# A change to a kernel

A Trainium2 kernel in Tile. Each change is traced through the code before it is run; then its result is given, and at the end why.

## The inputs

From the reference program:

~~~python
D_MODEL = 1024
BATCH = 1
SEQ = 1024
DEPTH = 1
CHUNK = 64
MIX_WIDTH = D_MODEL
POOL_WIDTH = D_MODEL // 2
POOL_GROUPS = 4
POOL_GROUP_DIM = POOL_WIDTH // POOL_GROUPS
POOL_WINDOWS = (2, 4, 8, 16)
GDN_WIDTH = MIX_WIDTH - POOL_WIDTH
GDN_HEADS = 4
GDN_HEAD_DIM = GDN_WIDTH // GDN_HEADS
CONV_WIDTH = 4
D_FF = 4 * D_MODEL
EPS = 1e-6
IN_WIDTH = POOL_WIDTH + 4 * GDN_WIDTH + 2 * GDN_HEADS
kernel_name = "hybrid_pool_gdn_trunk"
_drawn_inputs = setup_inputs
def setup_inputs(seed: int = 0) -> dict:
    key = jax.random.key(seed)
    ks = jax.random.split(key, 16)
    nrm = jax.random.normal
    H, Dh = GDN_HEADS, GDN_HEAD_DIM
    x = nrm(ks[0], (BATCH, SEQ, D_MODEL), jnp.float32)
    norm_mix = 1.0 + 0.02 * nrm(ks[1], (DEPTH, D_MODEL), jnp.float32)
    w_in = nrm(ks[2], (DEPTH, D_MODEL, IN_WIDTH), jnp.float32) * D_MODEL ** -0.5
    conv_w = nrm(ks[3], (DEPTH, CONV_WIDTH, 3 * GDN_WIDTH), jnp.float32) * CONV_WIDTH ** -0.5
    w_pool = nrm(ks[4], (DEPTH, POOL_GROUPS, POOL_GROUP_DIM, POOL_GROUP_DIM), jnp.float32) * POOL_GROUP_DIM ** -0.5
    pool_scale = 1.0 + 0.1 * nrm(ks[5], (DEPTH, POOL_WIDTH), jnp.float32)
    a_log = jnp.log(jax.random.uniform(ks[6], (DEPTH, H), jnp.float32, 1.0, 16.0))
    dt = jnp.exp(jax.random.uniform(ks[7], (DEPTH, H), jnp.float32, math.log(1e-3), math.log(1e-1)))
    dt_bias = dt + jnp.log(-jnp.expm1(-dt))
    gdn_norm = 1.0 + 0.02 * nrm(ks[8], (DEPTH, Dh), jnp.float32)
    w_out = nrm(ks[9], (DEPTH, MIX_WIDTH, D_MODEL), jnp.float32) * MIX_WIDTH ** -0.5
    norm_mlp = 1.0 + 0.02 * nrm(ks[10], (DEPTH, D_MODEL), jnp.float32)
    w_up = nrm(ks[11], (DEPTH, D_MODEL, D_FF), jnp.float32) * D_MODEL ** -0.5
    w_down = nrm(ks[12], (DEPTH, D_FF, D_MODEL), jnp.float32) * D_FF ** -0.5
    norm_final = 1.0 + 0.02 * nrm(ks[13], (D_MODEL,), jnp.float32)
    return {"x": x, "norm_mix": norm_mix, "w_in": w_in, "conv_w": conv_w, "w_pool": w_pool,
            "pool_scale": pool_scale, "a_log": a_log, "dt_bias": dt_bias, "gdn_norm": gdn_norm,
            "w_out": w_out, "norm_mlp": norm_mlp, "w_up": w_up, "w_down": w_down,
            "norm_final": norm_final}
def setup_inputs(seed=0):
    import zlib
    import numpy as np
    out = dict(_drawn_inputs(seed))
    spreads = {}
    factors = {'norm_mix': 3.284,
     'gdn_norm': 20.044,
     'norm_mlp': 11.431,
     'norm_final': 20.313,
     'pool_scale': 2.874}
    for name, (base, spread) in spreads.items():
        noise = np.random.default_rng([zlib.crc32(name.encode()), seed]).standard_normal(out[name].shape)
        drawn = base * np.exp(spread * noise) if base else spread * noise
        out[name] = __import__('jax').numpy.asarray(drawn.astype(out[name].dtype))
    for name, factor in factors.items():
        out[name] = (out[name] * factor).astype(out[name].dtype)
    return out
~~~

## The kernel

This version passes the check below. Parts that the changes do not touch are left out, as marked.

~~~python
from contextlib import ExitStack
import concourse.bass as bass
import concourse.tile as tile
from concourse import mybir
from concourse._compat import with_exitstack
F32 = mybir.dt.float32
F32R = mybir.dt.float32r
F16 = mybir.dt.float16
AF = mybir.ActivationFunctionType
ALU = mybir.AluOpType
PSUM = bass.MemoryType.PSUM
P = 128
D = 1024
S = 1024
FF = 4096
KT = D // P
NT = S // P
NH = 4
HALF = 512
CH = HALF // P
EPS = 1e-6
@with_exitstack
def hybrid_trunk(ctx, tc, x, norm_mix, w_in, conv_w, w_pool, pool_scale, a_log, dt_bias,
                 gdn_norm, w_out, norm_mlp, w_up, w_down, norm_final, out):
    nc = tc.nc
    V, A, G, T = nc.vector, nc.scalar, nc.gpsimd, nc.tensor
    class Clocked:
        now = 0.0
        def matmul(self, out, lhsT, rhs, start, stop, goes_on=False):
            n = 1
            for d in rhs.shape[1:]:
                n *= d
            rate = {F16: n, F32R: n if n >= 256 else 4 * n}.get(rhs.dtype, 4 * max(n, P))
            self.now += rate / 2400
            T0.matmul(out, lhsT, rhs, start=start, stop=stop, skip_group_check=goes_on)
        def transpose(self, out, in_, identity):
            self.now += 2 * P / 2400
            T0.transpose(out, in_, identity)
# ... lines 39 to 42 left out
    def opened(**kw):
        c = tc.tile_pool(**kw)
        return c, c.__enter__()
    def close(c):
        c.__exit__(None, None, None)
    const = ctx.enter_context(tc.tile_pool(name="const", bufs=1))
    ws = ctx.enter_context(tc.tile_pool(name="ws", bufs=2))
    big = ctx.enter_context(tc.tile_pool(name="big", bufs=9))
    psa = ctx.enter_context(tc.tile_pool(name="psa", bufs=2, space=PSUM))
    def acc_bank():
        return psa.tile([P, HALF], F32, name="acc", tag="acc")
    def big_tile(nm, shape, dt=F32):
        return big.tile([P] + shape, dt, name=nm, tag="big")
    xin = {}
    def load_x(i):
        xin[i] = []
        for j in range(2):
            t = big_tile("xin", [2, D])
            for e in range(2):
                r0 = (CH * i + 2 * j + e) * P
                nc.sync.dma_start(out=t[:, e, :], in_=x2[r0:r0 + P, :])
            xin[i].append(t)
    ident = const.tile([P, P], F32, name="ident")
    G.memset(ident, 1.0)
    G.affine_select(ident, ident, pattern=[[-1, P]], compare_op=ALU.is_equal, fill=0.0, base=0, channel_multiplier=1)
    mhalf = const.tile([P, 4], F32, name="mhalf")
# ... lines 69 to 73 left out
    def turned(nm, *srcs):
        n = sum(src.shape[0] for src in srcs)
        rows = cvp.tile([n, P], F32, name=f"r{nm}", tag="cy")
        r0 = 0
        for src in srcs:
            nc.sync.dma_start(out=rows[r0:r0 + src.shape[0]], in_=src)
            r0 += src.shape[0]
        return rows, const.tile([P, n], F32, name=nm)
    def turn_rows(rows, cols):
        n = cols.shape[-1]
        pc = work_bank()
        T.transpose(pc[:, :n], rows, ident[:n, :n])
        A.copy(cols, pc[:, :n])
    def work_bank():
        return psg.tile([P, HALF], F32, name="bank", tag="bank")
# ... lines 89 to 92 left out
    def split_w(src, shape, eng, hp=None, ht="wh", lt="wl", bufs=5, rp=None, rbufs=3):
        raw = (rp or ws).tile(shape, F32, name="raw", tag="raw", bufs=rbufs)
        last["load"] = nc.sync.dma_start(out=raw, in_=src)
        hp = hp or ws
        hi = hp.tile(shape, F32R, name=ht, tag=ht, bufs=bufs)
        lo = hp.tile(shape, F32R, name=lt, tag=lt, bufs=bufs)
        A.copy(hi, raw)
        eng.tensor_tensor(lo, raw, hi.bitcast(F32), op=ALU.subtract)
        return hi, lo
    def mm3(acc, wh, wl, mh, ml, first, last, goes_on=False):
        T.matmul(acc, wh, mh, first, False, goes_on)
        T.matmul(acc, wh, ml, False, False, goes_on)
        T.matmul(acc, wl, mh, False, last, goes_on)
    def mm3_steps(acc, wh, wl, mh, ml, first, last):
        T.matmul(acc, wh, mh, start=first, stop=False)
        yield
        T.matmul(acc, wh, ml, start=False, stop=False)
        yield
        T.matmul(acc, wl, mh, start=False, stop=last)
        yield
    def rsqrt(s):
        n = s.shape[-1]
        last["rsqrt"] = G.tensor_tensor(s, s, mhalf[:, :n], op=ALU.pow)
    def rms_rstd(src, junk, st):
        A.activation(junk, src, AF.Square, accum_out=st)
        V.tensor_scalar(st, st, 1.0 / D, EPS, op0=ALU.mult, op1=ALU.add)
        rsqrt(st)
    def rms_tokens(src, xn):
        st = ws.tile([P, 1], F32, name="st", tag="st", bufs=4)
        rms_rstd(src, xn, st)
        V.tensor_scalar(xn, src, st, None, op0=ALU.mult)
    def turn(xs, k, pt, js=range(4)):
        for j in js:
            T.transpose(pt[:, j * P:(j + 1) * P], xs[j][:, k * P:(k + 1) * P], ident)
    def weigh(pt, k, hi, lo, nw):
        A.activation(hi, pt, AF.Copy, scale=nw[:, k:k + 1])
        last["lo"] = V.scalar_tensor_tensor(lo, pt, nw[:, k:k + 1], hi, op0=ALU.mult, op1=ALU.subtract)
    def u_part(i, q):
        return [upp.tile([P, 4, HALF], F32R, name=f"u{m}{i}", tag=f"u{m}", bufs=2) for m in "hl"]
    def norm_u(i):
        xs = []
        for j in range(2):
            xn = big_tile("xn", [2, D])
            for e in range(2):
                rms_tokens(xin[i][j][:, e, :], xn[:, e, :])
                xs.append(xn[:, e, :])
        return xs
# ... lines 140 to 146 left out
        th, tl = u_part(0, q)
# ... lines 148 to 151 left out
    wv = w_in2.rearrange("(k p) c -> p k c", p=P)
    def in_weights(col, eng):
        return [split_w(wv[:, 2 * b:2 * b + 2, col:col + 256], [P, 2, 256], eng) for b in range(4)]
    first_weights = in_weights(512 + 512, G)
# ... lines 156 to 161 left out
    pscale, gnorm, nmlp = cols[:, 48:52], const.tile([P, 1], F32, name="gnorm"), cols[:, 53:61]
    alog_b = const.tile([P, NH], F32, name="alog_b")
    dtb_b = const.tile([P, NH], F32, name="dtb_b")
    nc.sync.dma_start(out=alog_b, in_=a_log.broadcast_to([P, NH]))
    nc.sync.dma_start(out=dtb_b, in_=dt_bias.broadcast_to([P, NH]))
    wab_r = gp.tile([P, KT, 8], F32, name="wab_r")
    nc.sync.dma_start(out=wab_r, in_=w_in2[:, 2560:2568].rearrange("(k p) c -> p k c", p=P))
    wab = gp.tile([P, KT, 16], F32R, name="wab")
# ... lines 170 to 173 left out
    low_t = cvp.tile([P, P], F32, name="low_t", tag="cy")
    G.memset(low_t, 1.0)
    G.affine_select(low_t, low_t, pattern=[[-1, P]], compare_op=ALU.is_gt, fill=0.0, base=0, channel_multiplier=1)
    u_r = gp.tile([P, P], F32R, name="u_r")
    V.tensor_copy(u_r, low_t)
    ones_f = cvp.tile([P, P], F32, name="ones_f", tag="cy")
    G.memset(ones_f, 1.0)
    ones_r = gp.tile([P, P], F32R, name="ones_r")
    V.tensor_copy(ones_r, ones_f)
    ones_c = gp.tile([P, 1], F32, name="ones_c")
    G.memset(ones_c, 1.0)
    ident_h = gp.tile([P, P], F16, name="ident_h")
    V.tensor_copy(ident_h, ident)
    upto = gp.tile([P, P], F32, name="upto")
    V.tensor_tensor(upto, ones_f, low_t, op=ALU.subtract)
    upto_r = gp.tile([P, P], F32R, name="upto_r")
    V.tensor_copy(upto_r, upto)
    lev = []
    for l in range(7):
        b = 1 << l
        m = gp.tile([P, P], F16, name=f"lev{l}")
# ... lines 195 to 198 left out
        G.affine_select(m3, m3, pattern=[[-2 * b, nb], [0, 2 * b]], compare_op=ALU.is_ge, fill=0.0, base=0,
                        channel_multiplier=1)
        G.affine_select(m3, m3, pattern=[[2 * b, nb], [0, 2 * b]], compare_op=ALU.is_gt, fill=0.0, base=b,
                        channel_multiplier=-1)
        lev.append(m)
    cnt_i = gp.tile([P, 16], mybir.dt.int32, name="cnt_i")
    G.iota(cnt_i, pattern=[[1, 16]], base=1, channel_multiplier=0)
    rcnt = gp.tile([P, 16], F32, name="rcnt")
    V.tensor_copy(rcnt, cnt_i)
    V.reciprocal(rcnt, rcnt)
    chalo = gp.tile([P, 12, 3], F32, name="chalo")
    phalo = gp.tile([P, NH, 16], F32, name="phalo")
    ready.close()
    flags, strands = {}, []
    def done(name, after=0.0):
        flags[name] = T.now + after
    def start(g):
        strands.append([g, T.now])
# ... lines 217 to 230 left out
    def run(dense):
        for r in dense:
            until = T.now + (r if isinstance(r, float) else 0.0)
            while T.now < until or isinstance(r, str) and not flags.get(r, T.now + 1) <= T.now:
                if not advance():
                    T.now += 0.1
            while advance():
                pass
    def finish():
        while strands:
            if not advance():
                T.now += 0.1
    sm = [P, CH, NH]
    def gates(i, hi, lo, res):
        def small(nm, dt=F32, keep=False):
            return gp.tile(sm, dt, name=f"{nm}{i}" if keep else nm, tag=f"{nm}{i}" if keep else nm)
# ... lines 247 to 250 left out
        abT = cvp.tile([16, HALF], F32, name="abT", tag="cy")
# ... lines 252 to 256 left out
        ab2 = gp.tile([P, CH, 16], F32, name="ab2", tag="ab2")
        A.copy(ab2, pa[:, :CH * 16].rearrange("p (c e) -> p c e", e=16))
        ab = gp.tile([P, CH, 8], F32, name="ab", tag="ab")
# ... lines 260 to 265 left out
        V.tensor_tensor(gs, ga, gs, op=ALU.max)
        A.activation(ge, gs, AF.Exp, scale=-1.0)
        V.tensor_scalar(gu, ge, 1.0, None, op0=ALU.add)
        V.tensor_scalar(gs, gu, -1.0, None, op0=ALU.add)
        V.tensor_tensor(gs, ge, gs, op=ALU.subtract)
        V.reciprocal(gr, gu)
        V.tensor_tensor(gs, gs, gr, op=ALU.mult)
        A.activation(gu, gu, AF.Ln)
        V.tensor_tensor(gu, gu, gs, op=ALU.add)
        V.tensor_scalar(ga, ga, 0.0, None, op0=ALU.max)
        V.tensor_tensor(ga, ga, gu, op=ALU.add)
        V.tensor_tensor(ga, ga, alog_b.unsqueeze(1).broadcast_to(sm), op=ALU.mult)
        V.tensor_copy(g_hi, ga)
        V.tensor_tensor(g_lo, ga, g_hi, op=ALU.subtract)
        A.activation(ge, ab[:, :, 4:8], AF.Exp, scale=-1.0)
        V.tensor_scalar(ge, ge, 1.0, None, op0=ALU.add)
# ... lines 282 to 289 left out
        V.tensor_tensor(kds, kds, beta, op=ALU.mult)
# ... lines 291 to 295 left out
    def conv_silu(i, acc, t, dst):
        cr = cvp.tile([P, 3 + HALF], F32, name="cr", tag="cr")
# ... lines 298 to 304 left out
        cy = cvp.tile([P, HALF], F32, name="cy", tag="cy")
        tap = [cols[:, e * 12 + t:e * 12 + t + 1] for e in range(4)]
        A.activation(cy, acc, AF.Copy, scale=tap[3])
        for e in range(3):
            V.scalar_tensor_tensor(cy, cr[:, e:e + HALF], tap[e], cy, op0=ALU.mult, op1=ALU.add)
        A.activation(dst, cy, AF.Tanh, scale=0.5)
        V.scalar_tensor_tensor(dst, dst, 1.0, cy, op0=ALU.add, op1=ALU.mult)
    def pool_group(i, acc, g, dst):
        w = 2 << g
        W = 16 + HALF
        pr = cvp.tile([P, W], F32, name="pr", tag="cr")
        if i == 0:
            V.memset(pr[:, 0:16], 0.0)
        else:
            V.tensor_copy(pr[:, 0:16], phalo[:, g, :])
        A.copy(pr[:, 16:], acc)
        if i == 0:
            V.tensor_copy(phalo[:, g, :], pr[:, HALF:HALF + 16])
        cur, n = pr, 1
        while n < w:
            nxt = cvp.tile([P, W], F32, name="nxt", tag="cy")
# ... lines 326 to 329 left out
        if i == 0:
            hd = gp.tile([P, 16], F32, name="hd", tag="gr")
            V.tensor_scalar(hd, rcnt, 1.0 / w, None, op0=ALU.max)
            V.tensor_tensor(hd, hd, cur[:, 16:32], op=ALU.mult)
            V.tensor_tensor(pr[:, 16:32], hd, pr[:, 16:32], op=ALU.subtract)
            o = 32
        V.scalar_tensor_tensor(pr[:, o:], cur[:, o:], 1.0 / w, pr[:, o:], op0=ALU.mult, op1=ALU.subtract)
        wr = cvp.tile([P, P], F32, name="wr", tag="wr", bufs=1)
        nc.sync.dma_start(out=wr, in_=w_pool[0, g])
        wgh = cvp.tile([P, P], F32R, name="wgh", tag="wgh", bufs=1)
        wgl = cvp.tile([P, P], F32R, name="wgl", tag="wgl", bufs=1)
        V.tensor_copy(wgh, wr)
        V.tensor_tensor(wgl, wr, wgh, op=ALU.subtract)
        ph = cvp.tile([P, HALF], F32R, name="ph", tag="ph", bufs=1)
        pl = cvp.tile([P, HALF], F32R, name="pl", tag="pl", bufs=1)
        A.copy(ph, pr[:, 16:])
        V.tensor_tensor(pl, pr[:, 16:], ph, op=ALU.subtract)
        yield 8.0 + g
        pp = work_bank()
        mm3(pp, wgh, wgl, ph, pl, True, True)
        A.activation(dst, pp, AF.Copy, scale=pscale[:, g:g + 1])
        done(f"p{i}{g}", 1.5)
    qT, kT, vT, zT, pT = {}, {}, {}, {}, {}
    COL = {"q": (512, qT), "k": (1024, kT), "v": (1536, vT), "z": (2048, zT), "p": (0, pT)}
    def project(i, what, eng, between=None):
        c0, dst = COL[what]
        hi, lo = u[i]
        dst[i] = big_tile(f"{what}T", [NH, HALF])
        for j in range(2):
            if j and between:
                yield from between()
            col = c0 + 256 * j
            wt = first_weights if i == 0 and what == "k" and j == 0 else in_weights(col, eng)
            acc = [acc_bank(), acc_bank()]
            for q in range(2):
                if i == 1 and what == "k" and j == 0:
                    yield f"u1{q}"
                for t in range(2):
                    for k in range(4 * q, 4 * q + 4):
                        wh, wl = (m[:, k % 2, t * P:(t + 1) * P] for m in wt[k // 2])
                        yield from mm3_steps(acc[t], wh, wl, hi[k], lo[k], k == 0, k == KT - 1)
                    if q == 0:
                        continue
                    h = 2 * j + t
                    d = dst[i][:, h, :]
                    if what == "p":
                        start(pool_group(i, acc[t], h, d))
                    elif what == "z":
                        A.activation(d, acc[t], AF.Tanh, scale=0.5)
                        V.scalar_tensor_tensor(d, d, 1.0, acc[t], op0=ALU.add, op1=ALU.mult)
                    else:
                        conv_silu(i, acc[t], "qkv".index(what) * 4 + h, d)
                if i == 0 and what == "p" and j == 1:
                    done(f"u0{q}")
        done(f"{what}{i}", 6.0)
    SLACK = 2.0
    KHOP = 8.0
    gts = {}
    hs = [P, NH, P]
    def bc(m):
        return m.unsqueeze(1).broadcast_to(hs)
    def bcol(m):
        return m.unsqueeze(2).broadcast_to(hs)
    def flat(m):
        return m.rearrange("p h c -> p (h c)")
    def gt(nm, bufs=1, dt=F32, shape=hs, tag=None):
        return gp.tile(shape, dt, name=nm, tag=tag or nm, bufs=bufs)
    def bank():
        return work_bank().rearrange("p (h c) -> p h c", h=NH)
    def mm(acc, lhsT, rhs, start=True, stop=True):
        for h in range(NH):
            T.matmul(acc[:, h, :], lhsT[:, h, :], rhs[:, h, :], start=start, stop=stop)
    def tr(acc, src):
        for h in range(NH):
            T.transpose(acc[:, h, :], src[:, h, :], ident)
    def squares(src, acc):
        junk = gt("junk", dt=F16, shape=[P, P])
        for h in range(NH):
            A.activation(junk, src[:, h, :], AF.Square, accum_out=acc[:, h:h + 1])
    def of_half(m, c):
        return m[c // CH][:, :, (c % CH) * P:(c % CH + 1) * P]
    def prepare(c, r):
        g_hi, g_lo, beta, kds, egl, eg, neg = (m[:, c % CH, :] for m in gts[c // CH])
        rh, rl = gt("rh", dt=F32R), gt("rl", dt=F32R)
        for dst, gg in ((rh, g_hi), (rl, g_lo)):
            for h in range(NH):
                A.activation(dst[:, h, :], upto, AF.Copy, scale=gg[:, h:h + 1].bitcast(F32))
        yield 2.0 * SLACK
        pd, pk = bank(), bank()
# ... lines 419 to 423 left out
        G.tensor_tensor(dec, dec, bc(upto), op=ALU.mult)
        ds = gt("ds", tag="rh")
        G.tensor_tensor(ds, dec, bc(ident), op=ALU.subtract)
        rk = gt("rk", 2, shape=[P, NH])
        squares(pk, rk)
# ... lines 429 to 431 left out
        V.tensor_tensor(kn, pk, bcol(rk), op=ALU.mult)
# ... lines 433 to 435 left out
        knT = gt("knT", 2)
        A.copy(knT, pn)
        kd = gt("kd", 2)
        G.tensor_tensor(kd, kn, bcol(kds), op=ALU.mult)
# ... lines 440 to 446 left out
        V.tensor_copy(m1, m)
        G.tensor_tensor(m2, m, m1, op=ALU.subtract)
        V.tensor_tensor(m1, m1, bc(ident_h), op=ALU.add)
        r.update(m1=m1, m2=m2, kd=kd, egl=egl, beta=beta, knT=knT, dec=dec, eg=eg, neg=neg)
        done(f"prepared{c}", 2.5 * SLACK)
    def query(c, r):
# ... lines 453 to 455 left out
        yield 1.0 * SLACK
        pa, ps = bank(), work_bank()
        mm(pa, r["knT"], qc)
        for h in range(NH):
            T.matmul(ps[:, h:h + 1], sq[:, h, :], ones_c, start=True, stop=True)
        at = gt("at", 2)
# ... lines 462 to 468 left out
    def invert(c, r):
# ... lines 470 to 472 left out
        V.tensor_tensor(b0, m1, bc(lev[0]), op=ALU.mult)
        V.tensor_tensor(tt, b0, bc(ident_h), op=ALU.add)
        yield 1.0 * SLACK
        pt = bank()
        for h in range(NH):
            T.matmul(pt[:, h, :], tt[:, h, :], ident_h, start=True, stop=True)
        A.copy(t, pt)
        yield 0.9 * SLACK
        for l in range(1, 7):
# ... lines 482 to 487 left out
            yield 1.0 * SLACK
            pt, ptt = bank(), bank()
            mm(pt, tt, xx)
            mm(ptt, xx, tt)
            t, tt = gt("t", 3, F16), gt("tt", 3, F16)
            A.copy(t, pt)
            A.copy(tt, ptt)
            if l < 6:
                yield 1.0 * SLACK
        r.update(t=t, tt=tt)
        done(f"inverted{c}", 1.0 * SLACK)
    def correct(c, r):
# ... lines 500 to 504 left out
        ee = gt("ee", dt=F16)
        V.tensor_tensor(ee, bc(ident), pe, op=ALU.subtract)
        yield 1.0 * SLACK
        p1 = bank()
        mm(p1, ee, tt)
        hh = gt("hh", dt=F16)
        V.tensor_tensor(hh, p1, tt, op=ALU.add)
        yield 1.0 * SLACK
        yield f"scan{c - 1}" if c else "v0"
        if c == CH:
            yield "v1"
# ... lines 516 to 519 left out
        V.tensor_tensor(ti, p2, tt, op=ALU.add)
        v = gt("v")
        A.activation(v, pv, AF.Copy, scale=0.5)
        r.update(v=v, ti=ti)
        done(f"corrected{c}", 1.0 * SLACK)
    state = [None]
    def scan(c, r):
        old = state[0]
        w = r["v"]
        if old is not None:
            pw = bank()
            mm(pw, r["knT"], old)
# ... lines 532 to 536 left out
        py = bank()
        mm(py, r["ti"], w)
        y = gt("y")
        A.copy(y, py)
        yield 1.0 * SLACK
        if c < NT - 1:
# ... lines 543 to 545 left out
            if old is None:
                V.tensor_copy(new, pst)
            else:
                for h in range(NH):
                    V.scalar_tensor_tensor(new[:, h, :], old[:, h, :], r["egl"][:, h:h + 1], pst[:, h, :], op0=ALU.mult,
# ... lines 551 to 553 left out
        mm(po, r["at"], y)
        if old is not None:
            pq, on = bank(), gt("on", tag="w")
            mm(pq, of_half(qT, c), old)
            A.copy(on, po)
            for h in range(NH):
                V.scalar_tensor_tensor(on[:, h, :], pq[:, h, :], r["eg"][:, h:h + 1], on[:, h, :], op0=ALU.mult,
# ... lines 561 to 565 left out
        rsqrt(so)
        on = po if old is not None else gt("on", tag="w")
        V.tensor_tensor(on, po, bcol(so), op=ALU.mult)
        done(f"scan{c}", 1.0)
        yield 4.0 * SLACK
        pt = bank()
        tr(pt, on)
        A.activation(of_half(qT, c), pt, AF.Copy, scale=gnorm)
        done(f"o{c}", 1.5)
    made = [{} for _ in range(NT)]
    def prepares():
        for c in range(NT):
            if c % CH == 0:
                yield f"k{c // CH}"
                yield f"gates{c // CH}"
            if c:
                yield f"queried{c - 1}"
            if c > 1:
                yield f"scan{c - 2}"
            yield from prepare(c, made[c])
    def queries():
        for c in range(NT):
            yield f"prepared{c}"
            if c % CH == 0:
                yield f"q{c // CH}"
            yield from query(c, made[c])
    def inverts():
        for c in range(NT):
            yield f"prepared{c}"
            yield from invert(c, made[c])
    def corrects():
        for c in range(NT):
            yield f"inverted{c}"
            yield from correct(c, made[c])
    def scans():
        for c in range(NT):
            yield f"corrected{c}"
            yield f"queried{c}"
            yield from scan(c, made[c])
    def second_u(xs):
        for q in range(2):
            yield f"u0{q}"
            th, tl = u_part(1, q)
            for k in range(4):
                pt = work_bank()
                turn(xs, 4 * q + k, pt)
                weigh(pt, 4 * q + k, th[:, k, :], tl[:, k, :], nmix)
                u[1][0].append(th[:, k, :])
                u[1][1].append(tl[:, k, :])
                yield 0.5
            done(f"u1{q}", 1.0)
    wov = w_out2.rearrange("(k p) n -> p k n", p=P)
    ht, pools = [], {}
    def load_h(i):
        for j in range(2):
            t = big_tile("h", [2, D])
            for e in range(2):
                r0 = (CH * i + 2 * j + e) * P
                nc.sync.dma_start(out=t[:, e, :], in_=x2[r0:r0 + P, :])
            ht.extend([t[:, 0, :], t[:, 1, :]])
    def wout_weights(n, ks):
        return [split_w(wov[:, k, n * HALF:(n + 1) * HALF], [P, HALF], V,
                        *((pools["wo"], "woh", "wol", 4) if k >= 4 else ())) for k in ks]
    def gate_out(t):
        i, cs = t // CH, (t % CH) * P
        o = qT[i][:, :, cs:cs + P]
        G.tensor_tensor(o, o, zT[i][:, :, cs:cs + P], op=ALU.mult)
    def out_split(t):
        i, cs = t // CH, (t % CH) * P
        mh = pools["mo"].tile([P, KT, P], F32R, name="mh", tag="mh")
        ml = pools["mo"].tile([P, KT, P], F32R, name="ml", tag="ml")
        for o, src in ((0, pT), (4, qT)):
            A.copy(mh[:, o:o + 4, :], src[i][:, :, cs:cs + P])
            V.tensor_tensor(ml[:, o:o + 4, :], src[i][:, :, cs:cs + P], mh[:, o:o + 4, :], op=ALU.subtract)
        return mh, ml
    def out_proj(t, n, wt, bank, parts=None):
        mh, ml = parts or out_split(t)
        acc = bank()
        for k in range(KT):
            wh, wl = wt[k]
            yield from mm3_steps(acc, mh[:, k, :], ml[:, k, :], wh, wl, k == 0, k == KT - 1)
        hsl = ht[t][:, n * HALF:(n + 1) * HALF]
        V.tensor_tensor(hsl, acc, hsl, op=ALU.add)
    def gated(ts):
        for t in ts:
            yield f"o{t}"
            gate_out(t)
            yield 1.0
            done(f"g{t}", 0.5)
    wt = {}
    def late_cols():
        yield 4.0
        turn_rows(rows, cols)
        V.tensor_scalar(gnorm, cols[:, 52:53], 0.5, None, op0=ALU.mult)
    def conv_done():
        for g in range(NH):
            yield f"p1{g}"
        close(cvc)
        pools["moc"], pools["mo"] = opened(name="mo", bufs=2, side="right")
        start(gated(range(CH)))
    def dense():
# ... lines 667 to 685 left out
        wt[0] = wout_weights(0, range(4))
        close(upc)
        pools["woc"], pools["wo"] = opened(name="wo", bufs=2)
        wt[0] += wout_weights(0, range(4, KT))
        load_h(0)
        for n in range(2):
            if n:
                wt[1] = wout_weights(1, range(KT))
            for t in range(CH):
                if not n:
                    yield f"g{t}"
                yield from out_proj(t, n, wt[n], acc_bank, parts)
                parts = None
        load_h(1)
        start(gated(range(CH, NT - 1)))
        for t in range(CH, NT - 1):
            yield f"g{t}"
            yield from out_proj(t, 1, wt[1], acc_bank)
    def norm_v(i, j):
        xn = big_tile("xn2", [2, D])
        for e in range(2):
            rms_tokens(ht[CH * i + 2 * j + e], xn[:, e, :])
        return [xn[:, 0, :], xn[:, 1, :]]
    run(dense())
    xs = norm_v(0, 0) + norm_v(0, 1)
    finish()
    gate_out(NT - 1)
    close(pools["moc"])
    close(gpc)
    pools["moc"], pools["mo"] = opened(name="mo2", bufs=2)
    parts = out_split(NT - 1)
    TH, TL = {}, {}
    u2c, u2p = opened(name="u2", bufs=1, side="right", reuse_waits="tile")
    ub = [P, 4, HALF]
    for i in (1, 2):
        TH[i], TL[i] = (u2p.tile(ub, F32R, name=f"t{m}{i}") for m in "hl")
    R = {21: u2p.tile(ub, F32, name="r21", tag="r21"), 11: big_tile("r11", [4, HALF])}
    w2c, w2p = opened(name="w2", bufs=4, side="right", reuse_waits="tile")
    def whole(g):
        for _ in g:
            pass
    def turn_first(xs):
        for k in range(KT):
            pt = acc_bank() if k < 2 else work_bank()
            turn(xs, k, pt)
            i, j = (1, k) if k < 4 else (2, k - 4)
            weigh(pt, k, TH[i][:, j, :], TL[i][:, j, :], nmlp)
            A.activation(R[11 if k < 4 else 21][:, j, :], pt, AF.Copy, scale=nmlp[:, k:k + 1])
    turn_first(xs)
    whole(out_proj(NT - 1, 1, wt[1], acc_bank, parts))
    wt[0] = [split_w(wov[:, k, :HALF], [P, HALF], V, *((w2p, "w2h", "w2l", 4, w2p, 6) if k >= 4 else (None, "wh", "wl", 5)))
             for k in range(KT)]
    whole(out_proj(4, 0, wt[0], work_bank))
    whole(out_proj(5, 0, wt[0], work_bank))
    ys = norm_v(1, 0)
    whole(out_proj(6, 0, wt[0], work_bank))
    whole(out_proj(7, 0, wt[0], work_bank))
    ys += norm_v(1, 1)
    close(pools["moc"])
    close(pools["woc"])
    close(w2c)
    u3c, u3p = opened(name="u3", bufs=1, side="right", reuse_waits="tile")
    u3 = lambda nm, dt: u3p.tile(ub, dt, name=nm, tag="u3", bufs=6)
    R[12], R[2] = (u3(f"r{n}", F32) for n in (12, 2))
    cpc, cp = opened(name="cp", bufs=9, reuse_waits="tile")
    hdp = ctx.enter_context(tc.tile_pool(name="hd", bufs=1, space=bass.MemoryType.DRAM))
    NPAIR = FF // 256
    NS = NPAIR // 2
    hd = [{i: hdp.tile([P, 2, HALF], F32, name=f"hd{s}_{i}") for i in range(1, 8)} for s in range(NS)]
    wuv = w_up2.rearrange("(k p) f -> p k f", p=P)
    def c_tile(nm):
        return cp.tile([P, HALF], F32, name=nm, tag="c")
    def turn_second(ys):
        R[22] = [c_tile("r22") for _ in range(4)]
        def block(r, j):
            return R[22][j] if r == 22 else R[r][:, j, :]
        for k in range(KT):
            pt = acc_bank() if k < 2 else work_bank()
            turn(ys, k, pt)
            j = k % 4
            A.activation(block(12 if k < 4 else 22, j), pt, AF.Copy, scale=nmlp[:, k:k + 1])
            if k < 4:
                V.tensor_tensor(R[11][:, j, :], R[12][:, j, :], R[11][:, j, :], op=ALU.subtract)
            else:
                V.tensor_tensor(R[2][:, j, :], R[22][j], R[11][:, j, :], op=ALU.subtract)
                G.tensor_tensor(R[12][:, j, :], R[22][j], R[12][:, j, :], op=ALU.subtract)
                G.tensor_tensor(R[21][:, j, :], R[21][:, j, :], R[2][:, j, :], op=ALU.subtract)
        for i, r in ((6, 2), (7, 12), (5, 11), (4, 21), (3, 22)):
            TH[i] = (big_tile(f"th{i}", [4, HALF], F32R) if i in (5, 4) else
                     u2p.tile(ub, F32R, name="th3", tag="r21") if i == 3 else u3(f"th{i}", F32R))
            TL[i] = big_tile("tl3", [4, HALF], F32R) if i == 3 else u3(f"tl{i}", F32R)
            for j in range(4):
                A.copy(TH[i][:, j, :], block(r, j))
                V.tensor_tensor(TL[i][:, j, :], block(r, j), TH[i][:, j, :].bitcast(F32), op=ALU.subtract)
    def split(src, shape, hp, ht, lt, bufs):
        hi = hp.tile(shape, F32R, name=ht, tag=ht, bufs=bufs)
        lo = hp.tile(shape, F32R, name=lt, tag=lt, bufs=bufs)
        A.copy(hi, src)
        V.tensor_tensor(lo, src, hi.bitcast(F32), op=ALU.subtract)
        return hi, lo
    raws, tmp, made2 = {}, {}, set()
    def up_load(p):
        raws[p] = big_tile("wu", [KT, 256])
        nc.sync.dma_start(out=raws[p], in_=wuv[:, :, p * 256:(p + 1) * 256])
    def up_ready(p, i):
        r = raws[p]
        a11, a12, a21, a22 = r[:, :4, :P], r[:, 4:, :P], r[:, :4, P:], r[:, 4:, P:]
        if i == 1:
            G.tensor_tensor(a21, a21, a22, op=ALU.add)
        if i == 6:
            G.tensor_tensor(a11, a21, a11, op=ALU.subtract)
        src = {1: a11, 2: a12, 3: a12, 4: a22, 5: a21, 6: a11, 7: a11}[i]
        if i == 7:
            G.tensor_tensor(a11, a22, a11, op=ALU.subtract)
        out = split(src, [P, 4, P], ws, "wh", "wl", 5)
        made2.add((p, i))
        if i in (2, 6) and {(p, 2), (p, 6)} <= made2:
            G.tensor_tensor(a12, a12, a11, op=ALU.subtract)
        return out
    def keep(p, i, t):
        nc.sync.dma_start(out=hd[p // 2][i][:, p % 2, :], in_=t)
    def hidden(src, dst):
        A.activation(dst, src, AF.Relu)
        A.activation(dst, dst, AF.Square)
    def combine(p):
        m = tmp.pop(p)
        h11, h21, h22, h12 = m["h11"], m["p1"], m["u3"], m["u2"]
        s1, s2, s4 = c_tile("s1"), c_tile("s2"), c_tile("s4")
        V.tensor_tensor(s1, h12, h22, op=ALU.add)
        keep(p, 5, s1)
        V.tensor_tensor(s2, s1, h11, op=ALU.subtract)
        keep(p, 6, s2)
        V.tensor_tensor(h12, h11, h12, op=ALU.subtract)
        keep(p, 7, h12)
        V.tensor_tensor(s4, h21, s2, op=ALU.subtract)
        keep(p, 3, s4)
    def up_product(p, i, w):
        m = tmp.setdefault(p, {})
        if i in (1, 6, 5):
            m[{1: "a", 6: "b", 5: "c"}[i]] = work_bank()
        acc = m[{1: "a", 2: "a", 6: "b", 7: "b", 4: "b", 5: "c", 3: "c"}[i]]
        for j in range(4):
            mm3(acc, w[0][:, j, :], w[1][:, j, :], TH[i][:, j, :], TL[i][:, j, :], i in (1, 6, 5) and j == 0, j == 3,
                i not in (1, 6, 5))
        if i == 1:
            m["p1"] = c_tile("p1")
            A.copy(m["p1"], acc)
        elif i == 2:
            m["h11"] = c_tile("h11")
            hidden(acc, m["h11"])
            keep(p, 1, m["h11"])
        elif i == 6:
            m["u2"] = ws.tile([P, HALF], F32, name="u2", tag="raw", bufs=3)
            V.tensor_tensor(m["u2"], acc, m["p1"], op=ALU.add)
        elif i == 7:
            m["u3"] = c_tile("u3") if p == 1 else ws.tile([P, HALF], F32, name="u3", tag="raw", bufs=3)
            V.tensor_tensor(m["u3"], acc, m["p1"], op=ALU.add)
        elif i == 5:
            V.tensor_tensor(m["u3"], acc, m["u3"], op=ALU.add)
            hidden(m["u3"], m["u3"])
            keep(p, 4, m["u3"])
        elif i == 4:
            V.tensor_tensor(m["p1"], acc, m["p1"], op=ALU.add)
            hidden(m["p1"], m["p1"])
            keep(p, 2, m["p1"])
        else:
            V.tensor_tensor(m["u2"], acc, m["u2"], op=ALU.add)
            hidden(m["u2"], m["u2"])
            combine(p)
    order = [(0, 1), (1, 1), (0, 2), (1, 2), "turn"]
    order += [(0, 6), (1, 6), (0, 7), (1, 7), (0, 5), (1, 5), (0, 4), (1, 4), (0, 3), (1, 3)]
    for p in range(2, NPAIR):
        order += [(p, i) for i in (1, 6, 2, 7, 5, 4, 3)]
    LEAD = 2
    first = {}
    for n, e in enumerate(order):
        if e != "turn" and e[0] not in first:
            first[e[0]] = n
    ready = {}
    todo = [e for e in order if e != "turn"]
    loaded = done_n = 0
    def get_ready(upto):
        nonlocal done_n, loaded
        while done_n < min(upto, len(todo)):
            p, i = todo[done_n]
            while loaded <= min(p + 1, NPAIR - 1):
                up_load(loaded)
                loaded += 1
            ready[(p, i)] = up_ready(p, i)
            done_n += 1
    used = 0
    for e in order:
        if e == "turn":
            turn_second(ys)
            continue
        get_ready(used + 1 + LEAD)
        up_product(*e, ready.pop(e))
        used += 1
    close(cpc)
    close(u3c)
    close(u2c)
    wrc, wr = opened(name="wr", bufs=4, side="right", reuse_waits="tile")
    xrc, xr = opened(name="xr", bufs=4, side="right", reuse_waits="tile")
    nfc, nf = opened(name="nf", bufs=1, side="right", reuse_waits="tile")
    spc, sp = opened(name="sp", bufs=3, side="right", reuse_waits="tile")
    w2c, w2 = opened(name="wr2", bufs=4, reuse_waits="tile")
    pair2 = [P, 2, HALF]
    nfin = nf.tile([P, D], F32, name="nfin")
    wdv = w_down2.rearrange("(s q e p) n -> s e p q n", s=NS, q=2, e=2)
    LOADS = {1: (11,), 2: (21,), 6: (22,), 5: (12, 11), 7: (22, 12), 3: (22,), 4: (21,)}
    kept, raw_x, raw_w = [], {}, {}
    def down_load(i, s):
        w = raw_w[(i, s)] = []
        for n, blk in enumerate(LOADS[i]):
            t = (wr if n == 0 else w2).tile(pair2, F32, name="w", tag="w")
            e, c = blk // 10 - 1, blk % 10 - 1
            nc.sync.dma_start(out=t, in_=wdv[s][e][:, :, c * HALF:(c + 1) * HALF])
            w.append(t)
        x = raw_x[(i, s)] = xr.tile(pair2, F32, name="x", tag="x")
        nc.sync.dma_start(out=x, in_=hd[s][i])
    def down_ready(i, s):
        x, w = raw_x.pop((i, s)), raw_w.pop((i, s))
        t = w[0]
        if i == 5:
            if s % 2 == 0:
                kept.append(big_tile("kept", [4, HALF]))
            t = kept[s // 2][:, 2 * (s % 2):2 * (s % 2) + 2, :]
            V.tensor_tensor(t, w[0], w[1], op=ALU.subtract)
        elif i == 6:
            t = kept[s // 2][:, 2 * (s % 2):2 * (s % 2) + 2, :]
            V.tensor_tensor(t, w[0], t, op=ALU.subtract)
        elif i == 7:
            V.tensor_tensor(t, w[0], w[1], op=ALU.subtract)
        elif i == 4:
            V.tensor_tensor(t, w[0], kept[s // 2][:, 2 * (s % 2):2 * (s % 2) + 2, :], op=ALU.subtract)
        if (i, s) == (1, 0):
            parts = [[split(o[:, q, :], [P, HALF], ws, "wh", "wl", 5) for o in (x, t)] for q in range(2)]
            return [(*parts[q][0], *parts[q][1]) for q in range(2)]
        (sh, sl), (th, tl) = (split(o, pair2, sp, f"{m}h", f"{m}l", 3) for o, m in ((x, "s"), (t, "t")))
        return [(sh[:, q, :], sl[:, q, :], th[:, q, :], tl[:, q, :]) for q in range(2)]
    TARGET = {1: (0, 0), 6: (0, 1), 7: (1, 1), 4: (1, 0), 2: (0, 0), 5: (1, 1), 3: (0, 1)}
    chains = {}
    def down_sums(i, t, sets, first, last):
        acc = chains[("a" if i in (1, 6, 7, 4) else "b", t)]
        ts = slice(t * P, (t + 1) * P)
        units = [u for ops in sets for u in ops]
        for n, (sh, sl, th, tl) in enumerate(units):
            mm3(acc, sh[:, ts], sl[:, ts], th, tl, first and i in (1, 2, 5) and n == 0, last and n == len(units) - 1,
                i not in (1, 2, 5))
        if last:
            m, n = TARGET[i]
            hsl = ht[CH * m + t][:, n * HALF:(n + 1) * HALF]
            V.tensor_tensor(hsl, acc, hsl, op=ALU.add)
            if i in (3, 7, 4):
                final(CH * m + t, [0, 1] if i == 3 else [1] if i == 7 else [0], i != 7)
    stats = {}
    def final(t, ns, last):
        if t not in stats:
            stats[t] = nf.tile([P, 2], F32, name="stf", tag="stf", bufs=8)
        st = stats[t]
        for n in ns:
            sl = slice(n * HALF, (n + 1) * HALF)
            junk = nf.tile([P, HALF], F32, name="junk", tag="junk", bufs=2)
            A.activation(junk, ht[t][:, sl], AF.Square, scale=1.0 / 32, accum_out=st[:, n:n + 1])
            V.tensor_tensor(ht[t][:, sl], ht[t][:, sl], nfin[:, sl], op=ALU.mult)
        if last:
            V.scalar_tensor_tensor(st[:, 0:1], st[:, 0:1], EPS, st[:, 1:2], op0=ALU.add, op1=ALU.add)
            rsqrt(st[:, 0:1])
            V.tensor_scalar(ht[t][:, :HALF], ht[t][:, :HALF], st[:, 0:1], None, op0=ALU.mult)
            nc.sync.dma_start(out=out2[t * P:(t + 1) * P, :HALF], in_=ht[t][:, :HALF])
            A.activation(ht[t][:, HALF:], ht[t][:, HALF:], AF.Copy, scale=st[:, 0:1])
            nc.sync.dma_start(out=out2[t * P:(t + 1) * P, HALF:], in_=ht[t][:, HALF:])
    todo = [(i, s) for i in (1, 2, 5, 6, 7, 3, 4) for s in range(NS)]
    ready, n_loaded, n_made = {}, 0, 0
    for n, (i, s) in enumerate(todo):
        while n_loaded < min(n + 4, len(todo)):
            down_load(*todo[n_loaded])
            n_loaded += 1
        if n == 8:
            nc.sync.dma_start(out=nfin, in_=norm_final.rearrange("(o n) -> o n", o=1).broadcast_to([P, D]))
        while n_made < min(n + 3, len(todo)):
            ready[todo[n_made]] = down_ready(*todo[n_made])
            n_made += 1
        if s == 0 and i in (1, 2, 5):
            for t in range(4):
                chains[("a" if i == 1 else "b", t)] = acc_bank() if i != 1 and t < 2 else work_bank()
        if (i, s) == (4, NS - 2):
            continue
        sets = [ready.pop((i, s))]
        if (i, s) == (4, NS - 1):
            sets.insert(0, ready.pop((i, s - 1)))
        for t in range(4):
            down_sums(i, t, sets, s == 0, s == NS - 1)
    close(w2c)
    close(spc)
    close(nfc)
    close(xrc)
    close(wrc)
    close(psgc)
_INS = ['x', 'norm_mix', 'w_in', 'conv_w', 'w_pool', 'pool_scale', 'a_log', 'dt_bias', 'gdn_norm',
        'w_out', 'norm_mlp', 'w_up', 'w_down', 'norm_final']
_OUTS = [((1, 1024, 1024), 'float32')]
def kernel(**inputs):
    import numpy as _np
    import concourse.bacc as _bacc
    import concourse.tile as _tile
    from concourse import mybir as _mybir
    from concourse.bass_utils import run_bass_kernel_spmd as _run
    nc = _bacc.Bacc("TRN2", target_bir_lowering=False, num_devices=1)
    arrays, args = {}, []
    for name in _INS:
        a = _np.ascontiguousarray(inputs[name])
        arrays[f"in_{name}_dram"] = a
        args.append(nc.dram_tensor(f"in_{name}_dram", a.shape, _mybir.dt.from_np(a.dtype), kind="ExternalInput").ap())
    for i, (shape, dtype) in enumerate(_OUTS):
        dt = _mybir.dt.from_np(_np.dtype(dtype))
        args.append(nc.dram_tensor(f"out_{i}_dram", shape, dt, kind="ExternalOutput").ap())
# ... lines 1003 to 1005 left out
    got = tuple(r.results[0][f"out_{i}_dram"] for i in range(len(_OUTS)))
    return got[0]
~~~

## The check

Each version is built for the chip and then run in the instruction-level simulator with its race detector on. The run must end, and the outputs must be finite and agree with the reference within bounds. A version can fail by a data race, a semaphore race, a deadlock, NaN or inf, wrong values, a read of memory that it has not written, or a refusal by the build. The simulator fills memory that was never written with NaN and refuses most reads of bytes that still belong to an earlier tile. Tile gives a tile its slot at its first write; tiles of one tag take their slots in the order in which the code first writes them, while other ready work may be reordered; a deadlock over slots is found when the kernel is built. The race detector takes semaphore waits and drains, with what follows from them, as order. Queue order serves between TensorE's matmuls and transposes, except in the row-tile case below; on another engine it does not order a compute instruction's write after an earlier compute instruction's read, whatever the distance. It also counts as data races, when nothing orders them, two engines on one PSUM bank and 32-partition quadrant, reads included; two matmuls from different row tiles of one tiling mode into one bank and quadrant; and two Pool instructions in which different Q7 cores both read or both write the same 16 partitions, the cores being counted from each operand's start partition. A wait on an engine's compute instruction covers its earlier compute instructions. Most reads of SBUF or PSUM bytes last written under another tensor's name are refused, padding included.

## Change 1, to the kernel above

~~~diff
--- before.py
+++ after.py
@@ -747,6 +747,7 @@
     u3c, u3p = opened(name="u3", bufs=1, side="right", reuse_waits="tile")
     u3 = lambda nm, dt: u3p.tile(ub, dt, name=nm, tag="u3", bufs=6)
     R[12], R[2] = (u3(f"r{n}", F32) for n in (12, 2))
+    TH[3], TL[3], TH[6], TL[6] = (u3(nm, F32R) for nm in ("th3", "tl3", "th6", "tl6"))
     cpc, cp = opened(name="cp", bufs=9, reuse_waits="tile")
     hdp = ctx.enter_context(tc.tile_pool(name="hd", bufs=1, space=bass.MemoryType.DRAM))
     NPAIR = FF // 256
@@ -755,28 +756,42 @@
     wuv = w_up2.rearrange("(k p) f -> p k f", p=P)
     def c_tile(nm):
         return cp.tile([P, HALF], F32, name=nm, tag="c")
+    turned_banks = {}
+    def weighed(r, k, x):
+        V.scalar_tensor_tensor(r, turned_banks[k], nmlp[:, k:k + 1], x, op0=ALU.mult, op1=ALU.subtract)
+    def parts_of(i, src):
+        for j in range(4):
+            A.copy(TH[i][:, j, :], src[j])
+            V.tensor_tensor(TL[i][:, j, :], src[j], TH[i][:, j, :].bitcast(F32), op=ALU.subtract)
+    def rows_of(r):
+        return [R[r][:, j, :] for j in range(4)]
     def turn_second(ys):
-        R[22] = [c_tile("r22") for _ in range(4)]
-        def block(r, j):
-            return R[22][j] if r == 22 else R[r][:, j, :]
         for k in range(KT):
-            pt = acc_bank() if k < 2 else work_bank()
+            pt = turned_banks[k] = acc_bank() if k in (0, 1, 6, 7) else work_bank()
             turn(ys, k, pt)
             j = k % 4
-            A.activation(block(12 if k < 4 else 22, j), pt, AF.Copy, scale=nmlp[:, k:k + 1])
             if k < 4:
-                V.tensor_tensor(R[11][:, j, :], R[12][:, j, :], R[11][:, j, :], op=ALU.subtract)
+                A.activation(R[12][:, j, :], pt, AF.Copy, scale=nmlp[:, k:k + 1])
+                weighed(R[11][:, j, :], k, R[11][:, j, :])
             else:
-                V.tensor_tensor(R[2][:, j, :], R[22][j], R[11][:, j, :], op=ALU.subtract)
-                G.tensor_tensor(R[12][:, j, :], R[22][j], R[12][:, j, :], op=ALU.subtract)
-                G.tensor_tensor(R[21][:, j, :], R[21][:, j, :], R[2][:, j, :], op=ALU.subtract)
-        for i, r in ((6, 2), (7, 12), (5, 11), (4, 21), (3, 22)):
-            TH[i] = (big_tile(f"th{i}", [4, HALF], F32R) if i in (5, 4) else
-                     u2p.tile(ub, F32R, name="th3", tag="r21") if i == 3 else u3(f"th{i}", F32R))
-            TL[i] = big_tile("tl3", [4, HALF], F32R) if i == 3 else u3(f"tl{i}", F32R)
-            for j in range(4):
-                A.copy(TH[i][:, j, :], block(r, j))
-                V.tensor_tensor(TL[i][:, j, :], block(r, j), TH[i][:, j, :].bitcast(F32), op=ALU.subtract)
+                weighed(R[2][:, j, :], k, R[11][:, j, :])
+        parts_of(6, rows_of(2))
+        for j in range(4):
+            weigh(turned_banks[4 + j], 4 + j, TH[3][:, j, :], TL[3][:, j, :], nmlp)
+    def operands_5():
+        TH[5], TL[5] = (big_tile(f"t{m}5", [4, HALF], F32R) for m in "hl")
+        parts_of(5, rows_of(11))
+    def operands_7():
+        for j in range(4):
+            weighed(R[12][:, j, :], 4 + j, R[12][:, j, :])
+        R[4] = [c_tile("r4") for _ in range(4)]
+        for j in range(4):
+            V.tensor_tensor(R[4][j], R[21][:, j, :], R[2][:, j, :], op=ALU.subtract)
+        TH[7], TL[7] = u3("th7", F32R), big_tile("tl7", [4, HALF], F32R)
+        parts_of(7, rows_of(12))
+    def operands_4():
+        TH[4], TL[4] = u2p.tile(ub, F32R, name="th4", tag="r21"), u3("tl4", F32R)
+        parts_of(4, R[4])
     def split(src, shape, hp, ht, lt, bufs):
         hi = hp.tile(shape, F32R, name=ht, tag=ht, bufs=bufs)
         lo = hp.tile(shape, F32R, name=lt, tag=lt, bufs=bufs)
@@ -790,26 +805,36 @@
     def up_ready(p, i):
         r = raws[p]
         a11, a12, a21, a22 = r[:, :4, :P], r[:, 4:, :P], r[:, :4, P:], r[:, 4:, P:]
+        eng = V if p < 2 else G
         if i == 1:
-            G.tensor_tensor(a21, a21, a22, op=ALU.add)
+            eng.tensor_tensor(a21, a21, a22, op=ALU.add)
         if i == 6:
-            G.tensor_tensor(a11, a21, a11, op=ALU.subtract)
+            eng.tensor_tensor(a11, a21, a11, op=ALU.subtract)
         src = {1: a11, 2: a12, 3: a12, 4: a22, 5: a21, 6: a11, 7: a11}[i]
         if i == 7:
-            G.tensor_tensor(a11, a22, a11, op=ALU.subtract)
-        out = split(src, [P, 4, P], ws, "wh", "wl", 5)
+            eng.tensor_tensor(a11, a22, a11, op=ALU.subtract)
+        if i == 1 and p < 2:
+            out = split(src, [P, 4, P], cp, "c", "c", 9)
+        else:
+            out = split(src, [P, 4, P], ws, "wh", "wl", 5)
         made2.add((p, i))
         if i in (2, 6) and {(p, 2), (p, 6)} <= made2:
-            G.tensor_tensor(a12, a12, a11, op=ALU.subtract)
+            eng.tensor_tensor(a12, a12, a11, op=ALU.subtract)
         return out
+    late = []
     def keep(p, i, t):
+        if p == NPAIR - 1 and i != 1:
+            late.append((p, i, t))
+        else:
+            store(p, i, t)
+    def store(p, i, t):
         nc.sync.dma_start(out=hd[p // 2][i][:, p % 2, :], in_=t)
     def hidden(src, dst):
         A.activation(dst, src, AF.Relu)
         A.activation(dst, dst, AF.Square)
     def combine(p):
         m = tmp.pop(p)
-        h11, h21, h22, h12 = m["h11"], m["p1"], m["u3"], m["u2"]
+        h11, h21, h22, h12 = m["h11"], m["p1"], m["v5"], m["u2"]
         s1, s2, s4 = c_tile("s1"), c_tile("s2"), c_tile("s4")
         V.tensor_tensor(s1, h12, h22, op=ALU.add)
         keep(p, 5, s1)
@@ -837,32 +862,28 @@
         elif i == 6:
             m["u2"] = ws.tile([P, HALF], F32, name="u2", tag="raw", bufs=3)
             V.tensor_tensor(m["u2"], acc, m["p1"], op=ALU.add)
+        elif i == 5:
+            m["v5"] = c_tile("v5") if p == 1 else ws.tile([P, HALF], F32, name="v5", tag="raw", bufs=3)
+            V.tensor_tensor(m["v5"], acc, m["p1"], op=ALU.add)
         elif i == 7:
-            m["u3"] = c_tile("u3") if p == 1 else ws.tile([P, HALF], F32, name="u3", tag="raw", bufs=3)
-            V.tensor_tensor(m["u3"], acc, m["p1"], op=ALU.add)
-        elif i == 5:
-            V.tensor_tensor(m["u3"], acc, m["u3"], op=ALU.add)
-            hidden(m["u3"], m["u3"])
-            keep(p, 4, m["u3"])
-        elif i == 4:
+            V.tensor_tensor(m["v5"], acc, m["v5"], op=ALU.add)
+            hidden(m["v5"], m["v5"])
+            keep(p, 4, m["v5"])
+        elif i == 3:
+            V.tensor_tensor(m["u2"], acc, m["u2"], op=ALU.add)
+            hidden(m["u2"], m["u2"])
+        else:
             V.tensor_tensor(m["p1"], acc, m["p1"], op=ALU.add)
             hidden(m["p1"], m["p1"])
             keep(p, 2, m["p1"])
-        else:
-            V.tensor_tensor(m["u2"], acc, m["u2"], op=ALU.add)
-            hidden(m["u2"], m["u2"])
             combine(p)
-    order = [(0, 1), (1, 1), (0, 2), (1, 2), "turn"]
-    order += [(0, 6), (1, 6), (0, 7), (1, 7), (0, 5), (1, 5), (0, 4), (1, 4), (0, 3), (1, 3)]
+    order = [(0, 1), (1, 1), lambda: turn_second(ys), (0, 2), (1, 2), operands_5, (0, 6), (1, 6), operands_7,
+             (0, 5), (1, 5), (0, 3), (1, 3), operands_4, (0, 7), (1, 7), (0, 4), (1, 4)]
     for p in range(2, NPAIR):
-        order += [(p, i) for i in (1, 6, 2, 7, 5, 4, 3)]
+        order += [(p, i) for i in (1, 6, 2, 5, 7, 3, 4)]
     LEAD = 2
-    first = {}
-    for n, e in enumerate(order):
-        if e != "turn" and e[0] not in first:
-            first[e[0]] = n
     ready = {}
-    todo = [e for e in order if e != "turn"]
+    todo = [e for e in order if not callable(e)]
     loaded = done_n = 0
     def get_ready(upto):
         nonlocal done_n, loaded
@@ -875,20 +896,18 @@
             done_n += 1
     used = 0
     for e in order:
-        if e == "turn":
-            turn_second(ys)
+        if callable(e):
+            e()
             continue
         get_ready(used + 1 + LEAD)
         up_product(*e, ready.pop(e))
         used += 1
-    close(cpc)
     close(u3c)
     close(u2c)
     wrc, wr = opened(name="wr", bufs=4, side="right", reuse_waits="tile")
     xrc, xr = opened(name="xr", bufs=4, side="right", reuse_waits="tile")
     nfc, nf = opened(name="nf", bufs=1, side="right", reuse_waits="tile")
     spc, sp = opened(name="sp", bufs=3, side="right", reuse_waits="tile")
-    w2c, w2 = opened(name="wr2", bufs=4, reuse_waits="tile")
     pair2 = [P, 2, HALF]
     nfin = nf.tile([P, D], F32, name="nfin")
     wdv = w_down2.rearrange("(s q e p) n -> s e p q n", s=NS, q=2, e=2)
@@ -897,7 +916,10 @@
     def down_load(i, s):
         w = raw_w[(i, s)] = []
         for n, blk in enumerate(LOADS[i]):
-            t = (wr if n == 0 else w2).tile(pair2, F32, name="w", tag="w")
+            if n and "w2" not in pools:
+                close(cpc)
+                pools["w2c"], pools["w2"] = opened(name="wr2", bufs=4, reuse_waits="tile")
+            t = (pools["w2"] if n else wr).tile(pair2, F32, name="w", tag="w")
             e, c = blk // 10 - 1, blk % 10 - 1
             nc.sync.dma_start(out=t, in_=wdv[s][e][:, :, c * HALF:(c + 1) * HALF])
             w.append(t)
@@ -961,6 +983,8 @@
         while n_loaded < min(n + 4, len(todo)):
             down_load(*todo[n_loaded])
             n_loaded += 1
+        while late:
+            store(*late.pop(0))
         if n == 8:
             nc.sync.dma_start(out=nfin, in_=norm_final.rearrange("(o n) -> o n", o=1).broadcast_to([P, D]))
         while n_made < min(n + 3, len(todo)):
@@ -976,7 +1000,7 @@
             sets.insert(0, ready.pop((i, s - 1)))
         for t in range(4):
             down_sums(i, t, sets, s == 0, s == NS - 1)
-    close(w2c)
+    close(pools["w2c"])
     close(spc)
     close(nfc)
     close(xrc)
~~~

### Trace

1. The hunks, in order.
 - `TH[3], TL[3], TH[6], TL[6]` now come from pool `u3` (tag "u3", 6 slots), after `R[12], R[2]`.
 - `turn_second` keeps the turned banks in `turned_banks`. `k in (0, 1, 6, 7)` use `acc_bank`, the rest `work_bank`. `R[22]` goes.
 - New `operands_5` takes two `big` tiles (`th5`, `tl5`). `operands_7` takes four `c` tiles, `th7` in `u3` and `tl7` in `big`. `operands_4` takes `th4` in tag "r21" and `tl4` in `u3`.
 - `up_ready`: VectorE replaces GpSimd for p < 2, and the i == 1 splits of p < 2 go to tag "c".
 - `keep`/`store`: stores of the last pair, except i == 1, wait in `late`.
 - `up_product`: new order 5, 7, 3, 4, with `u3` renamed `v5` and `combine` after i == 4.
 - `order` holds callables, with `(0, 2), (1, 2)` after the turn.
 - `close(cpc)` and the opening of `wr2` move into `down_load`, and `close(w2c)` becomes `close(pools["w2c"])`.

2. Algebra of the products. Bank "b" starts at 6 and continues at 7; bank "c" starts at 5 and continues at 3. New: `u2` = b6 + p1, then + (c5 + c3). `v5` = c5 + p1, then + (b6 + b7). `p1` = p1 + (b6 + b7 + b4). Old: `u3` = (b6 + b7) + p1, then + c5, and b4 and c3 the same. The values match. `combine` now runs last, after `hidden(m["p1"], ...)`, and all its four inputs are made by then.

3. Weight edits of the raw tile. i = 1 forms a21 + a22; i = 6 forms a21 - a11. i = 5 reads a21, untouched by 7. i = 7 writes a11 = a22 - a11 after 6 was split, i = 3 reads a12, and i = 4 reads a22. The `a12 - a11` update occurs once {2, 6} are both made, before 7 in either order. For p = 0 it is at i = 6, for p ≥ 2 at i = 2. It closes.

4. Operand algebra. `weighed` computes pt*nmlp - x with one PSUM input and a pointer scalar in SBUF. R11 = r12 - r11; R2 = r22 - R11; R12 = r22 - R12 in `operands_7`; R4 = R21 - R2; TH3/TL3 are the split of r22 by `weigh`. The values match the old ones. `R[12]` changes only after `R[11]` has read its bank and `x`, so no old value is lost.

5. Tag "u3", six slots. First writes in code order: r12, r2, th6, tl6, th3, tl3, which fills six. `th7` is first written by `A.copy(TH[7][:, 0, :], R[12][:, 0, :])`. Does it need the slot of the tile it reads? R[2]'s last reader is `V.tensor_tensor(R[4][j], R[21][:, j, :], R[2][:, j, :], ...)`, before it in the code, so R[2] frees a slot from the pool. `tl4` gets r12's slot after `parts_of(7, ...)`. It closes.

6. Tag "c", nine slots. The i == 1 splits hold 4 until products (0,1) and (1,1) end, with two `p1` beside them. Then `h11` twice, `r4` four times and `v5` for p == 1: 2 + 2 + 4 + 1 = 9. It fits; a [P, 4, P] tile is 2048 bytes per partition, as is [P, HALF].

7. Tag "big", nine slots of 8 KiB. Live when the up phase starts: four `h` tiles from `load_h(0)` and `load_h(1)`, which `down_sums` still updates; `r11`; two `xn2` tiles behind `ys`. That is 7. The two `xs` tiles are gone after `turn_first`.
 First order entry (0, 1): `get_ready(0 + 1 + 2)` walks todo[0..2] = (0,1), (1,1), (0,2). For p = 0, `while loaded <= min(p + 1, ...)` loads wu0 and wu1: 9 slots used. For p = 1 it loads wu2, the next "big" tile in code order. It waits for a slot, and a `ys` tile frees one when the transposes of `turn_second` are done.

8. Next first writes in "big": `th5`, `tl5` (both in `operands_5`), then `tl7`. After `turn_second` both `ys` tiles are free. wu2 takes one and `th5` the other. Count: 4 h + r11 + wu0 + wu1 + wu2 + th5 = 9. `tl5` is the tenth.
 Who can release for `tl5`? r11 is read by `V.tensor_tensor(TL[i][:, j, :], src[j], ...)` with src = `rows_of(11)`, the very instruction that makes the first write of `tl5`. So r11 cannot be released before `tl5` has a slot. `th5` is read by the same instruction, and by products (0,5) and (1,5).

9. Could wu0 be released by later work moved ahead? Its last reader is the split of (0, 4) from a22. The splits in tag "wh" (5 slots) come in order (0,2), (1,2), (0,6), (1,6), (0,5), (1,5), (0,3), (1,3), (0,7), (1,7), (0,4). Products (0,2), (1,2), (0,6), (1,6) need only TH[2] and TH[6], so their slots free. Then (0,5), (1,5), (0,3), (1,3), (0,7) hold all five, and (1,7) needs one back.
 - Product (0,5) reads `TL[5][:, j, :]`, not written.
 - Product (0,3) continues bank "c", which (0,5) must start, so it waits too; (1,3) waits on (1,5) alike.
 - Product (0,7) reads TH[7], TL[7]. `tl7` is in "big" behind `tl5`, so it waits.
 So (1,7)'s split gets no slot, (0,4) follows it in the tag, and wu0 stays held. wu1 is read by (1,4) later still, and wu2 by pair 2.

10. Does that reasoning also condemn the old code? There `th5` was in "big" but `tl5` in `u3` (r12's slot, free after the split of 7). `th4` took r11's slot after `parts 5`. Then 4 h + wu0..wu2 + th5 + th4 = 9, and `tl3` was the tenth. It could wait for wu0, since the splits up to (0,3) need only products of 6, 7, 5 and 4, none of which reads `TL[3]`. So the old form has a way out. The new form asks for the tenth tile earlier, while r11 is still its own source.

11. Remaining places. PSUM: banks 4 to 7 of the turn stay held until `weigh` and `weighed` in `operands_7`. Products (0,2), (1,2) continue bank "a", and `work_bank` for "b" of pair 0 comes before `operands_7`. The count of `psg` slots is left out, so this stays open. Late stores: `while late: store(...)` runs after the first loads, (1,0) to (1,3), of slices s = 0..3, while `late` belongs to slice 7, so no load reads too early. `close(cpc)` occurs at the first load with two blocks, i = 5, after those stores. It closes.

12. Weighing. The circular wait on "big" follows from slot counts and code order alone: `tl5` waits for r11, whose release waits for the instruction writing `tl5`, and the other holders wait on products that read `TL[5]`. It holds on every schedule and should be met when the kernel is built, before any value exists. The forecast is a deadlock over slots.

Verdict before the run: it deadlocks (chance of passing: 6 in 100).

### Result

The version deadlocked.

~~~text
DeadlockException: Deadlock detected!
Tile tl5_6017 (needed by I-6019, InstTensorTensor from kernel.py::765) is waiting for a slot of tag 'big' of pool 'big' (bufs=9); all of that tag's slots are held by h_4597, h_4600, h_5269, h_5272, r11_5485, th5_6016, wu_5850, wu_5852, wu_5859.
Tile wh_6145 (needed by I-6147, InstTensorCopy from kernel.py::798) is waiting for a slot of tag 'wh' (without tag= or offset=, a tile's tag is its name) of pool 'ws' (bufs=5); all of that tag's slots are held by wh_6026, wh_6045, wh_6086, wh_6105, wh_6125.
Tile tl4_6165 (needed by I-6167, InstTensorTensor from kernel.py::765) is waiting for a slot of tag 'u3' of pool 'u3' (bufs=6); all of that tag's slots are held by r12_5783, th3_5785, th6_5787, th7_6076, tl3_5786, tl6_5788.
If the tiles on a line above must be live at the same time, raise bufs= for their tag or give some of them another tag.
  line 1027, in kernel: with _tile.TileContext(nc, schedule_with_timeline_sim=True) as tc:
~~~

## Trying a fix

Steps 8 and 9 found it: `tl5_6017` is the tenth "big" tile beside four `h`, `r11_5485`, `th5_6016` and three `wu`; the `wh` and `tl4` lines follow. Operands 5 and 7 leave room for two raw tiles, so `wu_5859`, which pair 2 alone reads, must come later.

~~~diff
--- before.py
+++ after.py
@@ -890,5 +890,5 @@
         while done_n < min(upto, len(todo)):
             p, i = todo[done_n]
-            while loaded <= min(p + 1, NPAIR - 1):
+            while loaded <= (1 if p < 2 else min(p + 1, NPAIR - 1)):
                 up_load(loaded)
                 loaded += 1
~~~

Four `h`, `r11`, two `wu`, `th5` and `tl5` make nine; `tl7` takes the slot of `r11`. Pair 2 and pair 3 load after the splits of (0, 4) and (1, 4) in code order, so their first writes come behind those of `th5`, `tl5` and `tl7`. Tag "c" peaks at nine. The later close of `cpc` leaves SBUF tight, and left-out bank counts stay unproved, but a pass is likely. Chance of passing: 84 in 100.

The patched version passed the check.

The run confirms the forecast: the patched version passed the simulator check, though it was not run on a chip. The changed bound cures the slot deadlock and keeps the new operand order. It gives up the early load of pair 2, and with it that load's overlap with the first products: pairs 2 and 3 are both requested when (2,1) is made ready. They inherit the slots of pairs 0 and 1, as the text before the run has it. SBUF space and the PSUM banks sufficed in this build.

## Why change 1 failed

The deciding rule is this: Tile gives slots in the code order of first writes, and a tile's slot returns only after its last reader. A first write whose source fills one of the slots cannot be served by that source's release. The load's lookahead of one pair turns this into a fault: with `p + 1`, entry (1,1) already loads pair 2, which no product needs before (2,1).

The early load also stood in the passing kernel. There it was harmless because `tl5` came from `u3`, and the tenth tile of "big", `tl3`, was first needed by (0,3) and (1,3), the last products of pairs 0 and 1.

On a chip. The build stops while the instructions are being ordered, so no program exists and nothing reaches a chip.

The trace in hindsight. The forecast was right. Steps 7, 8 and 9 decided it. One detail in step 10 is unfounded: "`tl5` in `u3` (r12's slot, free after the split of 7)". In the old loop `R[2]` is released earlier, after the split of 6 and the update of R[21], so `tl5` can take its slot and `tl4` that of `R[12]`; the conclusion that the old form has a way out stands. Step 11 left the bank count of `psg` open because its opening is not printed; the message names no PSUM tag, and the patched version, which keeps those banks, settles it for the check. No second fault showed.

To carry over. When operand tiles move into a full tag, list its holders at each new first write, prefetched loads included, and check whether the holder expected to leave is read by the very instruction that makes that write, or by work that waits for it.
